# A change to a kernel

A Trainium2 kernel in Tile. Each change is traced through the code before it is run; then its result is given, and at the end why.

## The inputs

From the reference program:

~~~python
D_MODEL = 1024
BATCH = 1
SEQ = 512
DEPTH = 2
GRID_W = 64
N_HEADS = 16
HEAD_DIM = D_MODEL // N_HEADS
NA_ROWS = 8
NA_COLS = 16
NA_QCOLS = NA_COLS
NA_KCOLS = 2 * NA_COLS
GQA_KV_HEADS = 4
GQA_GROUP = N_HEADS // GQA_KV_HEADS
Q_BLOCK = 128
ROPE_THETA = 10000.0
ROPE_PAIRS = HEAD_DIM // 4
N_GROUPS = 4
EXPERTS_PER_GROUP = 8
N_EXPERTS = N_GROUPS * EXPERTS_PER_GROUP
TOP_K = 2
D_EXPERT = D_MODEL // 2
MOE_BLOCK = 128
N_MIXERS = 2
N_NA_LAYERS = (DEPTH + 1) // 2
N_GQA_LAYERS = DEPTH // 2
DEEPNORM_ALPHA = (2 * DEPTH) ** 0.25
DEEPNORM_BETA = (8 * DEPTH) ** -0.25
ADA_INIT = 0.2
LN_EPS = 1e-5
RMS_EPS = 1e-6
kernel_name = "hybrid_natten_gqa_hmoe_deepnorm"
_drawn_inputs = setup_inputs
def setup_inputs(seed: int = 0) -> dict:
    key = jax.random.key(seed)
    ks = jax.random.split(key, 20)
    f32 = jnp.float32
    D = D_MODEL
    inv = D ** -0.5
    kvd = GQA_KV_HEADS * HEAD_DIM
    def nrm(k, shape, scale):
        return jax.random.normal(k, shape, f32) * scale
    na_cols = jnp.concatenate([jnp.ones((2 * D,), f32), jnp.full((D,), DEEPNORM_BETA, f32)])
    gqa_cols = jnp.concatenate([jnp.ones((D + kvd,), f32), jnp.full((kvd,), DEEPNORM_BETA, f32)])
    return {
        "x": nrm(ks[0], (BATCH, SEQ, D), 1.0),
        "c": nrm(ks[1], (BATCH, D), 1.0),
        "ada_w": nrm(ks[2], (DEPTH, D, 6 * D), ADA_INIT * inv),
        "ada_b": nrm(ks[3], (DEPTH, 6 * D), 0.01),
        "ln_g": 1.0 + nrm(ks[4], (DEPTH, 2, D), 0.01),
        "ln_b": nrm(ks[5], (DEPTH, 2, D), 0.01),
        "na_w_qkv": nrm(ks[6], (N_NA_LAYERS, D, 3 * D), inv) * na_cols,
        "na_rpb": nrm(ks[7], (N_NA_LAYERS, N_HEADS, 2 * NA_ROWS - 1, 2 * NA_COLS - 1), 0.1),
        "na_w_o": nrm(ks[8], (N_NA_LAYERS, D, D), inv * DEEPNORM_BETA),
        "gqa_w_qkv": nrm(ks[9], (N_GQA_LAYERS, D, D + 2 * kvd), inv) * gqa_cols,
        "gqa_q_norm": 1.0 + nrm(ks[10], (N_GQA_LAYERS, HEAD_DIM), 0.01),
        "gqa_k_norm": 1.0 + nrm(ks[11], (N_GQA_LAYERS, HEAD_DIM), 0.01),
        "gqa_w_o": nrm(ks[12], (N_GQA_LAYERS, D, D), inv * DEEPNORM_BETA),
        "moe_w_group": nrm(ks[13], (DEPTH, D, N_GROUPS), inv),
        "moe_b_group": nrm(ks[14], (DEPTH, N_GROUPS), 0.01),
        "moe_w_expert": nrm(ks[15], (DEPTH, D, N_EXPERTS), inv),
        "moe_b_expert": nrm(ks[16], (DEPTH, N_EXPERTS), 0.01),
        "moe_w_gate": nrm(ks[17], (DEPTH, N_EXPERTS, D, D_EXPERT), inv),
        "moe_w_up": nrm(ks[18], (DEPTH, N_EXPERTS, D, D_EXPERT), inv),
        "moe_w_down": nrm(ks[19], (DEPTH, N_EXPERTS, D_EXPERT, D), (D_EXPERT ** -0.5) * DEEPNORM_BETA),
    }
def setup_inputs(seed=0):
    import zlib
    import numpy as np
    out = dict(_drawn_inputs(seed))
    spreads = {}
    factors = {'ada_b': 3.914,
     'na_rpb': 8.0,
     'gqa_q_norm': 26.347,
     'gqa_k_norm': 27.419,
     'moe_b_group': 6.971,
     'moe_b_expert': 6.032}
    for name, (base, spread) in spreads.items():
        noise = np.random.default_rng([zlib.crc32(name.encode()), seed]).standard_normal(out[name].shape)
        drawn = base * np.exp(spread * noise) if base else spread * noise
        out[name] = __import__('jax').numpy.asarray(drawn.astype(out[name].dtype))
    for name, factor in factors.items():
        out[name] = (out[name] * factor).astype(out[name].dtype)
    return out
~~~

## The kernel

This version passes the check below. Parts that the changes do not touch are left out, as marked.

~~~python
import numpy as np
from contextlib import ExitStack
import concourse.bass as bass
import concourse.tile as tile
from concourse import mybir
from concourse.bass import ds
F32 = mybir.dt.float32
F32R = mybir.dt.float32r
BF16 = mybir.dt.bfloat16
I32 = mybir.dt.int32
AF = mybir.ActivationFunctionType
OP = mybir.AluOpType
AX = mybir.AxisListType
PSUM = bass.MemoryType.PSUM
P = 128
D = 1024
S = 512
NT = S // P
KD = D // P
H = 16
HD = 64
E = 32
F = 512
CAP = 64
NITEM = 16
DEPTH = 2
ALPHA = (2 * DEPTH) ** 0.25
LN_EPS = 1e-5
RMS_EPS = 1e-6
BIG = 1.0e30
# ... lines 31 to 36 stand in the diff
    def __init__(self, ctx, tc, a, out, dbg=None):
# ... lines 38 to 43 stand in the diff
        self.held = [0, 0]
    def dump(self, name, ap):
        if name in self.dbg:
# ... lines 47 to 67 stand in the diff
                    add(("kv", c), a["wkv1"][c])
                for c in range(4):
                    add(("q1", c), a["wq1"][c])
            for h in range(2):
# ... lines 72 to 78 stand in the diff
                        for i in range(2):
                            add(("gu", l, 2 * j + i, n, kh), a["gu"][l, 2 * j + i, n, kh])
                for fh in range(2):
                    for i in range(2):
                        add(("dn", l, 2 * j + i, fh), a["dn"][l, 2 * j + i, fh])
            self.wend = getattr(self, "wend", []) + [len(wl)]
    def open_x(self, pool, l, n):
        self.wx, self.size = (pool, self.wend[l]), [NWB, n]
    def close_x(self):
        self.wx, self.size = None, [NWB, 0]
    def W(self, key):
        i = self.wpos[key]
        if key in self.wt:
# ... lines 92 to 101 stand in the diff
            self.held[n] += self.wi != i
            self.wi += 1
        return self.wt.pop(key)[0]
    def rstd(self, pool, v, n, eps, extra, tag, out=None):
        nc = self.nc
        t = pool.tile([P, n], F32, name=tag + "t", bufs=2)
        nc.vector.tensor_scalar(t, v, eps, None, op0=OP.add)
        r = pool.tile([P, n], F32, name=tag + "r", bufs=2)
        nc.scalar.activation(r, t, AF.Ln)
        nc.scalar.activation(r, r, AF.Exp, scale=-0.5)
# ... lines 112 to 118 left out
        out = r if out is None else out
        nc.vector.tensor_tensor(out, r, u, op=OP.mult)
        return out
    def mm(self, out, l, r, start, stop, **kw):
        self.nc.tensor.matmul(out, l, r, start=start, stop=stop, **kw)
    def tr(self, out, in_):
        self.nc.tensor.transpose(out, in_, self.ident)
    def act_table(self, name):
        self.tc.keep_in_program_order(self.nc.scalar.preload_act_table_set(name))
    def split(self, pool, src, shape, bufs):
        nc = self.nc
        h = pool.tile(list(shape), F32R, name="wh", bufs=bufs)
        lo = pool.tile(list(shape), F32R, name="wl", bufs=bufs)
        nc.scalar.activation(h, src, AF.Copy)
        nc.gpsimd.tensor_tensor(lo, src, h.bitcast(F32), op=OP.subtract)
# ... lines 134 to 140 stand in the diff
        self.close_x()
        def const(name, shape, pool=cst):
            t = pool.tile(list(shape), F32, name="c_" + name)
            nc.gpsimd.dma_start(t, a[name])
            return t
# ... lines 146 to 154 stand in the diff
        self.lnc = const("lnc", [P, DEPTH, 4, KD])
        self.mod = [cst.tile([P, F], F32, name=f"mod{l}") for l in range(DEPTH)]
        self.col = [cst.tile([P, 4, KD], F32, name=f"col{l}") for l in range(DEPTH)]
        self.late = False
        self.act_table("natural_log_exp_and_others")
        self.csil = cst.tile([P, KD], F32, name="csil")
        nc.scalar.activation(self.csil, self.cT, AF.Exp, scale=-1.0)
        nc.vector.tensor_scalar(self.csil, self.csil, 1.0, None, op0=OP.add)
        nc.vector.reciprocal(self.csil, self.csil)
        nc.vector.tensor_tensor(self.csil, self.cT, self.csil, op=OP.mult)
        self.cst = cst
        for l in range(DEPTH):
            self.layer(l)
    def late_consts(self):
        nc, a, cst = self.nc, self.a, self.cst
        self.iota64 = self.const("iota64", [P, CAP])
        self.iom = self.const("iom", [P, E])
        self.rb = [cst.tile([P, 36], F32, name=f"rb{l}") for l in range(DEPTH)]
        self.wr = [self.const(f"wr{l}", [P, KD, 36]) for l in range(DEPTH)]
        for l in range(DEPTH):
            nc.gpsimd.dma_start(self.rb[l], bcast(a[f"rb{l}"], [P, 36]))
        self.tri = cst.tile([P, P], BF16, name="trib")
# ... lines 177 to 179 left out
        self.ones = cst.tile([P, P], BF16, name="ones")
        nc.gpsimd.memset(self.ones, 1.0)
    def ada_cols(self, pool, mod, dst, js, tag):
        nc = self.nc
        pc = pool.tile([P, 4, NR], F32, name=tag)
        for i in range(4):
            self.mm(pc[:, i, :], mod[:, 128 * i:128 * i + 128], self.indc, True, True)
        for n, j, one in js:
            nc.vector.tensor_scalar(dst[:, n].rearrange("p (j i) -> p j i", j=2),
                                    pc[:, :, j:j + 2].rearrange("p i j -> p j i"), one, None, op0=OP.add)
    def row(self, ps, l, j):
# ... lines 191 to 197 stand in the diff
                s = self.csil[:, 4 * h + k:4 * h + k + 1]
                if h == 0 and k == 0:
# ... lines 200 to 208 stand in the diff
        g1 = pool.tile([P, D], F32, name="kd", bufs=1)
        for h in range(2):
            ps = pp.tile([P, F], F32, name="pj")
            self.row(ps, l, 4 + h)
            nc.vector.tensor_scalar(g1[:, 512 * h:512 * h + 512], ps, 1.0, None, op0=OP.add)
        for h in range(2):
            for kh in range(2):
                z = self.W(("wo", l, h, kh)).rearrange("p (k n) -> p k n", k=4)
                w[h, kh] = z
                nc.gpsimd.tensor_tensor(z, z, bcast(g1[:, None, 512 * h:512 * h + 512], [P, 4, F]), op=OP.mult)
        return w
    def fold_cols(self, out_s, out_b, g, b, sc, sh):
        nc = self.nc
# ... lines 222 to 238 stand in the diff
        V = qv.tile([P, NT, D], F32, name="V")
        V6 = qv.tile([P, NT - 1, D], F32, name="V6")
        QK = {(n, i): qv.tile([P, S], F32, name=f"qk{n}_{i}") for i in range(8) for n in range(2)}
        with tc.tile_pool(reuse_waits="tile", name="m0", bufs=1) as pool, tc.tile_pool(reuse_waits="tile", name="m0p", bufs=5, space=PSUM) as pp:
            Z = pool.tile([P, KD, 64], F32, name="Z")
            nc.gpsimd.memset(Z, 0.0)
            nc.vector.tensor_copy(Z[:, :, 32], self.csil)
            self.Zo = self.cst.tile([P, 64], F32, name="Zo")
            nc.gpsimd.memset(self.Zo, 0.0)
            nc.gpsimd.memset(self.Zo[:, 32:33], 1.0)
# ... lines 249 to 291 stand in the diff
                    for i in range(2):
                        wh, wl = self.split(pool, w[:, :, 128 * i:128 * i + 128], [P, 1024], 4)
                        wh, wl = (z.rearrange("p (k n) -> p k n", k=KD) for z in (wh, wl))
                        ps = pp.tile([P, S], F32, name="pj")
                        for k in range(KD):
                            self.mm(ps, wh[:, k], hH[:, k, :], k == 0, False)
                            self.mm(ps, wh[:, k], hL[:, k, :], False, False)
                            self.mm(ps, wl[:, k], hH[:, k, :], False, k == KD - 1)
                        q = QK[n, 2 * c + i]
                        if n == 0:
# ... lines 302 to 308 stand in the diff
            k0 = (0, 64, 192, 256)[b]
            ty = (0, 1, 1, 2)[b]
            po = rz = None
            for i in range(8):
                bi = pool.tile([P, 2, 256], F32, name="bias", bufs=3)
                nc.scalar.dma_start(bi, a["nab"][i, ty])
                if i % 4 == 0:
                    po = pp.tile([P, 4, P], F32, name="po", bufs=1)
                    rz = pool.tile([P, 4, 2], F32, name="rz", bufs=3)
                pr = pool.tile([P, 2, 256], F32, name="pr", bufs=4)
                s = pool.tile([P, 1, 2], F32, name="st", bufs=6)
                pss = [pp.tile([P, 256], F32, name="ps", bufs=3) for _ in range(2)]
                for h in range(2):
                    r = slice(64 * h, 64 * h + 64)
                    self.mm(pss[h], QK[0, i][r, 128 * b:128 * b + 128], QK[1, i][r, k0:k0 + 256], True, True)
                for h in range(2):
                    nc.vector.tensor_tensor_reduce(out=pr[:, h, :], in0=pss[h], in1=bi[:, h, :], scale=-1.0,
                                                   scalar=3.0e38, op0=OP.add, op1=OP.min, accum_out=s[:, 0, h:h + 1])
                for h in range(2):
                    nc.scalar.activation(pr[:, h, :], pr[:, h, :], AF.Exp, bias=s[:, 0, h:h + 1], scale=-1.0,
                                         accum_out=rz[:, i % 4, h:h + 1])
                pt = pp.tile([P, 2, 2, P], F32, name="pt")
                for h in range(2):
                    for kt in range(2):
                        self.tr(pt[:, h, kt, :], pr[:, h, 128 * kt:128 * kt + 128])
                t = pool.tile([P, 2, 2, P], F32, name="pts", bufs=3)
                nc.scalar.activation(t, pt, AF.Copy)
                for kt in range(2):
                    for h in range(2):
                        hs = slice(128 * i + 64 * h, 128 * i + 64 * h + 64)
                        vv = (V[:, kt, hs], V6[:, kt, hs], V6[:, 1 + kt, hs], V[:, 2 + kt, hs])[b]
                        self.mm(po[64 * h:64 * h + 64, i % 4, :], vv, t[:, h, kt, :], kt == 0, kt == 1)
# ... lines 341 to 343 left out
    def mixer1(self, st):
        nc, a, tc = self.nc, self.a, self.tc
        qv = st.enter_context(tc.tile_pool(reuse_waits="tile", name="qv1", bufs=1))
        kHL = [qv.tile([P, 4, S], F32R, name=n) for n in ("kHH", "kLL")]
        V = qv.tile([P, NT, 256], F32, name="V")
        qS = [qv.tile([P, NT, 4, P], F32R, name=f"qS{c}") for c in range(4)]
        with tc.tile_pool(reuse_waits="tile", name="m1", bufs=1) as pool, tc.tile_pool(reuse_waits="tile", name="m1p", bufs=3, space=PSUM) as pp:
            rt = pool.tile([P, 4, NT, HD], F32, name="rt")
            nc.gpsimd.dma_start(rt[:, 0:2], a["rope"])
            gn = pool.tile([P, 4, HD], F32, name="gn")
            for i in range(4):
                nc.gpsimd.dma_start(gn[:, i, :], bcast(a["gain"][i:i + 1], [P, HD]))
            for i in (2, 3, 0, 1):
                nc.gpsimd.tensor_tensor(rt[:, i], rt[:, i % 2], bcast(gn[:, i:i + 1, :], [P, NT, HD]), op=OP.mult)
            hH = pool.tile([P, KD, S], F32R, name="hTH")
# ... lines 359 to 365 stand in the diff
                for t in range(NT):
                    ts = slice(128 * t, 128 * t + 128)
                    ps = pp.tile([P, 4, HD], F32, name="pj")
                    po = ps.rearrange("p h d -> p (h d)")
                    for k in range(KD):
                        c = slice(256 * (k % 4), 256 * (k % 4) + 256)
                        wh, wl = hl[k // 4]
                        self.mm(po, hH[:, k, ts], wh[:, c], k == 0, False)
                        self.mm(po, hH[:, k, ts], wl[:, c], False, False)
                        self.mm(po, hL[:, k, ts], wh[:, c], False, k == KD - 1)
                    yield t, ps
            def rope(ps, t, which, ss):
                sq = pool.tile([P, 4, HD], F32, name="sq", bufs=1)
                nc.scalar.activation(sq, ps, AF.Square)
                nc.vector.tensor_reduce(ss[:, t, :], sq, axis=AX.X, op=OP.add)
                t1 = pool.tile([P, 4, HD], F32, name="t1", bufs=2)
                t2 = pool.tile([P, 4, HD], F32, name="t2", bufs=2)
                nc.vector.tensor_tensor(t1, ps, bcast(rt[:, 2 * which, t:t + 1, :], [P, 4, HD]), op=OP.mult)
# ... lines 384 to 386 left out
                for f in range(2):
                    nc.vector.tensor_tensor(tv[:, :, :, f, :], pv[:, :, :, 1 - f, :],
                                            bcast(sv[:, None, :, f, :], [P, 4, 2, 16]), op=OP.mult)
# ... lines 390 to 396 left out
            kk = {}
            for t, ps in proj(("kv", 0)):
                t1, t2 = rope(ps, t, 1, ss)
                kk[t] = pool.tile([P, 4, HD], F32, name="kk", bufs=4)
                nc.vector.tensor_tensor(kk[t], t1, t2, op=OP.add)
            r = root(ss, 1.0)
            for t in range(NT):
                nc.vector.tensor_tensor(kk[t], kk[t], bcast(r[:, t, :, None], [P, 4, HD]), op=OP.mult)
                kd = pool.tile([P, 2, 4, 2, HD], F32R, name="kd", bufs=1)
                for d in range(2):
                    nc.scalar.activation(kd[:, 0, :, d, :], kk[t], AF.Copy)
                nc.vector.tensor_tensor(kd[:, 1, :, 0, :], kk[t], kd[:, 0, :, 0, :].bitcast(F32), op=OP.subtract)
                nc.gpsimd.tensor_tensor(kd[:, 1, :, 1, :], kk[t], kd[:, 0, :, 1, :].bitcast(F32), op=OP.subtract)
                for n in range(2):
                    pt = pp.tile([P, 4, P], F32, name="pt")
                    for h in range(4):
                        self.tr(pt[:, h, :], kd[:, n, h].bitcast(F32))
                    if n:
                        nc.vector.tensor_copy(kHL[n][:, :, 128 * t:128 * t + 128], pt)
                    else:
                        nc.scalar.activation(kHL[n][:, :, 128 * t:128 * t + 128], pt, AF.Copy)
            for t, ps in proj(("kv", 1)):
                nc.scalar.activation(V[:, t, :], ps, AF.Copy)
            for c in range(4):
                ss = pool.tile([P, NT, 4], F32, name="ss", bufs=2)
                qq = {}
                for t, ps in proj(("q1", c)):
                    t1, t2 = rope(ps, t, 0, ss)
                    qq[t] = pool.tile([P, 4, HD], F32, name="kk", bufs=4)
                    nc.gpsimd.tensor_tensor(qq[t], t1, t2, op=OP.add)
                r = root(ss, HD ** -0.5)
                for t in range(NT):
                    nc.vector.tensor_tensor(qq[t], qq[t], bcast(r[:, t, :, None], [P, 4, HD]), op=OP.mult)
                    qd = pool.tile([P, 4, 2, HD], F32R, name="qd", bufs=2)
                    nc.scalar.activation(qd[:, :, 0, :], qq[t], AF.Copy)
                    nc.vector.tensor_tensor(qd[:, :, 1, :], qq[t], qd[:, :, 0, :].bitcast(F32), op=OP.subtract)
                    pt = pp.tile([P, 4, P], F32, name="pt")
                    for h in range(4):
                        self.tr(pt[:, h, :], qd[:, h].bitcast(F32))
                    nc.scalar.activation(qS[c][:, t], pt, AF.Copy)
            wo = self.load_wo(1, pool, pp)
            for h in range(2):
                pg = pp.tile([P, F], F32, name="pj")
                self.row(pg, 0, 16 + h)
                pb = pp.tile([P, F], F32, name="pj")
                self.row(pb, 0, 18 + h)
                for t in range(NT):
                    x = self.X[t][:, 512 * h:512 * h + 512]
                    nc.vector.tensor_tensor(x, x, pg, op=OP.mult)
                    nc.vector.tensor_tensor(x, x, pb, op=OP.add)
        def attention(t, pool, pp, oT):
            for i in range(2):
                PT = []
                rz = pool.tile([P, 4, 2], F32, name="rz", bufs=3)
                for x in range(2):
                    c = 2 * i + x
                    pT = pool.tile([P, NT, 4, P], F32, name="PT", bufs=3)
                    PT.append(pT)
                    for j in range(4):
                        ps = pp.tile([P, S], F32, name="ps", bufs=3)
                        for n in range(2):
                            self.mm(ps, qS[c][:, t, j, :], kHL[n][:, c, :], n == 0, n == 1)
                        s = pool.tile([P, 1], F32, name="st", bufs=6)
                        nc.vector.tensor_reduce(s[:, 0:1], ps, axis=AX.X, op=OP.max, negate=True)
                        pr = pool.tile([P, S], F32, name="pr", bufs=4)
                        nc.scalar.activation(pr, ps, AF.Exp, bias=s[:, 0:1], accum_out=rz[:, j, x:x + 1])
                        pt = pp.tile([P, NT, P], F32, name="pt")
                        for kt in range(NT):
                            self.tr(pt[:, kt, :], pr[:, 128 * kt:128 * kt + 128])
                        if j % 2:
                            nc.vector.tensor_copy(pT[:, :, j, :], pt)
                        else:
                            nc.scalar.activation(pT[:, :, j, :], pt, AF.Copy)
                po = pp.tile([P, 4, P], F32, name="po", bufs=1)
                for kt in range(NT):
                    for x in range(2):
                        c = 2 * i + x
                        self.mm(po[64 * x:64 * x + 64], V[:, kt, 64 * c:64 * c + 64], PT[x][:, kt], kt == 0, kt == 3)
                self.scaled(pool, pp, oT[:, 4 * i:4 * i + 4, :], po, rz)
        return attention, wo
    def scaled(self, pool, pp, dst, po, rz):
# ... lines 478 to 480 left out
        nc.vector.tensor_copy(e, bcast(rz[:, :, :, None], [P, 4, 2, 64]))
        pt = pp.tile([P, 4, P], F32, name="pt")
        for j in range(4):
            self.tr(pt[:, j, :], e[:, j].rearrange("p a b -> p (a b)"))
        r = pool.tile([P, 4, P], F32, name="rzb", bufs=1)
        nc.scalar.activation(r, pt, AF.Copy)
        nc.vector.tensor_tensor(dst, po, r, op=OP.mult)
    def layer(self, l):
        nc, a, tc, X = self.nc, self.a, self.tc, self.X
        st = ExitStack()
        attention, w = (self.mixer1 if l else self.mixer0)(st)
        with tc.tile_pool(reuse_waits="tile", name=f"wx{l}", bufs=NWX, side="right") as wx:
            self.open_x(wx, l, NWX)
            rs = ExitStack()
            wk = rs.enter_context(tc.tile_pool(reuse_waits="tile", name=f"wk{l}", bufs=1, side="right"))
            pp = rs.enter_context(tc.tile_pool(reuse_waits="tile", name=f"wkp{l}", bufs=2, space=PSUM))
            at = st.enter_context(tc.tile_pool(reuse_waits="tile", name=f"at{l}", bufs=1))
# ... lines 498 to 500 left out
            nc.vector.tensor_tensor(wr, self.wr[l], bcast(A2[:, 0, :, None], [P, KD, 36]), op=OP.mult)
            rb = wk.tile([P, 36], F32, name="rbs")
            ps = pp.tile([P, 36], F32, name="pt")
            for k in range(KD):
                self.mm(ps, bcast(A2[:, 1, k:k + 1], [P, P]), self.wr[l][:, k, :], k == 0, k == KD - 1)
            nc.vector.tensor_tensor(rb, ps, self.rb[l], op=OP.add)
            lg = wk.tile([P, NT, 36], F32, name="lg")
            def project(t, oT):
                for h in range(2):
                    pw = pp.tile([P, F], F32, name="pw")
                    for k in range(KD):
                        self.mm(pw, oT[:, k, :], w[h, k // 4][:, k % 4, :], k == 0, k == KD - 1)
                    x = X[t][:, 512 * h:512 * h + 512]
                    nc.vector.scalar_tensor_tensor(x, x, ALPHA, pw, op0=OP.mult, op1=OP.add)
                self.norm(wk, X[t])
                hx = wk.tile([P, KD, P], F32, name="hx", bufs=2)
                for g in range(2):
                    pt = pp.tile([P, 4, P], F32, name="pt")
                    for k in range(4):
                        self.tr(pt[:, k, :], X[t][:, 512 * g + 128 * k:512 * g + 128 * k + 128])
                    nc.scalar.activation(hx[:, 4 * g:4 * g + 4, :], pt, AF.Copy)
                pl = pp.tile([P, 36], F32, name="pt")
                for k in range(KD):
                    self.mm(pl, hx[:, k, :], wr[:, k, :], k == 0, k == KD - 1)
                nc.vector.tensor_tensor(lg[:, t, :], pl, rb, op=OP.add)
            oTs = []
            for t in range(NT):
                oTs.append(wk.tile([P, KD, P], F32, name="oT", bufs=2))
                attention(t, at, pp, oTs[t])
# ... lines 530 to 538 stand in the diff
            with tc.tile_pool(reuse_waits="tile", name=f"hp{l}", bufs=1) as hp:
                zH = [hp.tile([P, D], F32R, name=f"zH{t}") for t in range(NT)]
                zL = [hp.tile([P, D], F32R, name=f"zL{t}") for t in range(NT)]
                G2 = hp.tile([P, D], F32, name="G2")
                rt = {"pos": hp.tile([P, NT, E], F32, name="pos"), "gate": hp.tile([P, NT, E], F32, name="gate"),
                      "cnt": hp.tile([P, E], F32, name="cnt"), "nb": hp.tile([P, E], F32, name="nb"),
                      "tot": hp.tile([P, 1], I32, name="tot"), "A2": hp.tile([P, 2, KD], F32, name="A2x"),
                      "mv": hp.tile([P, NT, 2], F32, name="mvx"), "rs": hp.tile([P, 2, NT], F32, name="rsx")}
                nc.vector.tensor_copy(rt["A2"], A2)
                project(NT - 1, oTs[NT - 1])
                for t in (NT - 1,) + tuple(range(NT - 1)):
                    nc.scalar.activation(zH[t], X[t], AF.Copy)
                    nc.vector.tensor_tensor(zL[t], X[t], zH[t].bitcast(F32), op=OP.subtract)
                self.router(l, wk, pp, lg, rt)
                for h in range(2):
                    ps = pp.tile([P, F], F32, name="pw")
# ... lines 555 to 569 left out
    def norm(self, pool, z):
# ... lines 571 to 574 left out
        nc.vector.tensor_scalar(z, z, mv[:, 0:1], r, op0=OP.subtract, op1=OP.mult)
    def router(self, l, pool, pp, lg, rt):
# ... lines 577 to 582 left out
        iom4 = bcast(self.iom[:, None, 0:4], [P, NT, 4])
        iom32 = bcast(self.iom[:, None, :], [P, NT, E])
        def first(x, iom, m, w):
            b = lambda v: bcast(v[:, :, None], [P, NT, w])
            o = tl(NT, w)
            nc.vector.tensor_reduce(m, x, axis=AX.X, op=OP.max)
            nc.vector.tensor_tensor(o, x, b(m), op=OP.is_equal)
            nc.vector.tensor_tensor(o, o, iom, op=OP.mult)
            ix = tl(NT)
            nc.vector.tensor_reduce(ix, o, axis=AX.X, op=OP.min)
            nc.vector.tensor_tensor(o, iom, b(ix), op=OP.is_equal)
            return o
        gm = tl(NT)
        og = first(g4, iom4, gm, 4)
        nc.vector.tensor_scalar(og, og, 1.0, BIG, op0=OP.subtract, op1=OP.mult)
        le = tl(NT, E)
        nc.vector.tensor_tensor(le.rearrange("p t (g e) -> p t g e", g=4),
                                lg[:, :, 4:36].rearrange("p t (g e) -> p t g e", g=4),
                                bcast(og[:, :, :, None], [P, NT, 4, 8]), op=OP.add)
        m1, m2 = tl(NT), tl(NT)
        M0 = first(le, iom32, m1, E)
        nc.vector.scalar_tensor_tensor(le, M0, -2.0 * BIG, le, op0=OP.mult, op1=OP.add)
        M1 = first(le, iom32, m2, E)
        M = pool.tile([P, NT, E], BF16, name="Mb")
        nc.vector.tensor_tensor(M, M0, M1, op=OP.add)
        pr = pp.tile([P, 5, E], F32, name="pt")
        for t in (NT,) + tuple(range(NT)):
            for s in range(min(t, NT - 1) + 1):
                self.mm(pr[:, t, :], self.tri if s == t else self.ones, M[:, s, :], s == 0, s == min(t, NT - 1))
        nc.vector.scalar_tensor_tensor(rt["pos"], pr[:, 0:NT, :], 1.0, M, op0=OP.add, op1=OP.mult)
        nc.vector.tensor_scalar(rt["pos"], rt["pos"], 1.0, None, op0=OP.subtract)
# ... lines 614 to 618 left out
        nc.vector.tensor_reduce(rt["nb"], nb, axis=AX.X, op=OP.add)
        tot = tl(1)
        nc.vector.tensor_reduce(tot, rt["nb"], axis=AX.X, op=OP.add)
        nc.vector.tensor_copy(rt["tot"], tot)
        eg = tl(NT, 4)
        nc.vector.tensor_tensor(eg, g4, bcast(gm[:, :, None], [P, NT, 4]), op=OP.subtract)
        nc.scalar.activation(eg, eg, AF.Exp)
        e1 = tl(NT)
        nc.vector.tensor_tensor(e1, m2, m1, op=OP.subtract)
        nc.scalar.activation(e1, e1, AF.Exp)
        zg = tl(NT)
        nc.vector.tensor_reduce(zg, eg, axis=AX.X, op=OP.add)
# ... lines 631 to 636 left out
        nc.vector.tensor_tensor(M0, M0, bcast(ga[:, :, None], [P, NT, E]), op=OP.mult)
        nc.vector.tensor_tensor(M1, M1, bcast(gb[:, :, None], [P, NT, E]), op=OP.mult)
        nc.vector.tensor_tensor(rt["gate"], M0, M1, op=OP.add)
    def overflow(self, l, zH, zL, G2, rt):
        nc, a, X, tc = self.nc, self.a, self.X, self.tc
        rv = nc.values_load(rt["tot"][0:1, 0:1], min_val=0, max_val=NITEM)
        with tc.If(rv > 0), tc.tile_pool(reuse_waits="tile", name=f"ov{l}", bufs=1) as pool, tc.tile_pool(reuse_waits="tile", name=f"ovp{l}", bufs=1, space=PSUM) as pp:
            off = pool.tile([P, E], F32, name="off")
            sh = pool.tile([P, 2, 64], F32, name="sh")
            nc.vector.memset(sh, 0.0)
            nc.vector.tensor_copy(sh[:, 0, 32:64], rt["nb"])
            for i, d in enumerate((1, 2, 4, 8, 16)):
                nc.vector.tensor_tensor(sh[:, (i + 1) % 2, 32:64], sh[:, i % 2, 32:64],
                                        sh[:, i % 2, 32 - d:64 - d], op=OP.add)
            nc.vector.tensor_tensor(off, sh[:, 1, 32:64], rt["nb"], op=OP.subtract)
            io = self.iota64
            c1, c2, df = (pool.tile([P, NITEM, E], F32, name=f"c{i}") for i in range(3))
            nc.vector.tensor_tensor(df, bcast(io[:, 0:NITEM, None], [P, NITEM, E]),
                                    bcast(off[:, None, :], [P, NITEM, E]), op=OP.subtract)
            nc.vector.tensor_scalar(c1, df, 0.0, None, op0=OP.is_ge)
            nc.vector.tensor_tensor(c2, df, bcast(rt["nb"][:, None, :], [P, NITEM, E]), op=OP.is_lt)
            nc.vector.tensor_tensor(c1, c1, c2, op=OP.mult)
            nc.vector.tensor_scalar(df, df, float(CAP), float(CAP), op0=OP.mult, op1=OP.add)
            nc.vector.tensor_tensor(df, df, c1, op=OP.mult)
            sub = pool.tile([P, NITEM], F32, name="sub")
            nc.vector.tensor_reduce(sub, df, axis=AX.X, op=OP.add)
            nc.vector.tensor_tensor(c2, c1, bcast(io[:, None, 0:E], [P, NITEM, E]), op=OP.mult)
            ef = pool.tile([P, NITEM], F32, name="ef")
            nc.vector.tensor_reduce(ef, c2, axis=AX.X, op=OP.add)
            ei = pool.tile([P, NITEM], I32, name="ei")
            nc.vector.tensor_copy(ei, ef)
            with tc.For_i(0, rv, 1) as it:
                es = nc.sync.value_load(ei[0:1, ds(it, 1)], min_val=0, max_val=E - 1)
                cs = pool.tile([P, E], F32, name="cs")
                nc.vector.tensor_copy(cs, c1[:, ds(it, 1), :].rearrange("p a e -> p (a e)"))
                so = pool.tile([P, 1], F32, name="so")
                nc.vector.tensor_copy(so, sub[:, ds(it, 1)])
                csb = bcast(cs[:, None, :], [P, NT, E])
# ... lines 675 to 678 left out
                nc.vector.tensor_reduce(pe, tm, axis=AX.X, op=OP.add)
                nc.vector.tensor_scalar(pe, pe, so, None, op0=OP.subtract)
                nc.vector.tensor_tensor(tm, rt["gate"], csb, op=OP.mult)
                nc.vector.tensor_reduce(ge, tm, axis=AX.X, op=OP.add)
                oh = pool.tile([P, NT, CAP], F32R, name="oh")
                nc.vector.tensor_tensor(oh, bcast(io[:, None, :], [P, NT, CAP]),
                                        bcast(pe[:, :, None], [P, NT, CAP]), op=OP.is_equal)
                xT = pool.tile([P, KD, CAP], F32, name="xTo")
                pg = pp.tile([P, KD, CAP], F32, name="gc")
                for k in range(KD):
                    for t in range(NT):
                        for x, hh in ((0, zH), (1, zL)):
                            self.mm(pg[:, k, :], hh[t][:, 128 * k:128 * k + 128], oh[:, t, :],
# ... lines 692 to 696 left out
                for n in range(2):
                    gu[n] = pp.tile([CAP, F], F32, name=f"gu{n}")
                    for kh in range(2):
                        w = pool.tile([P, 4, F], F32, name="ow")
                        nc.sync.dma_start(w, a["gu"][l, ds(es, 1), n, kh].rearrange("a p (k n) -> (a p) k n", k=4))
                        for k in range(4):
                            self.mm(gu[n], xT[:, 4 * kh + k, :], w[:, k, :], kh == 0 and k == 0, kh == 1 and k == 3)
                h = pool.tile([CAP, F], F32, name="h")
# ... lines 705 to 711 left out
                pd = pp.tile([CAP, 2, F], F32, name="pd")
                for fh in range(2):
                    w = pool.tile([P, 2, D], F32, name="ow")
                    nc.sync.dma_start(w, a["dn"][l, ds(es, 1), fh].rearrange("a p (k n) -> (a p) k n", k=2))
                    for f in range(2):
                        for x in range(2):
                            self.mm(pd[:, x, :], hT[:, 2 * fh + f, :], w[:, f, 512 * x:512 * x + 512],
                                    fh == 0 and f == 0, fh == 1 and f == 1)
                psl = pp.tile([CAP, 4], F32, name="tp")
                for t in range(NT):
                    self.mm(psl[:, 0:1], oh[:, t, :].bitcast(F32), ge[:, t:t + 1], t == 0, t == NT - 1)
                gs = pool.tile([CAP, 1], F32, name="gs")
                nc.vector.tensor_copy(gs, psl[:, 0:1])
                y = pool.tile([CAP, D], F32, name="y")
                nc.vector.scalar_tensor_tensor(y, pd.rearrange("p a n -> p (a n)"), gs, G2[0:CAP],
                                               op0=OP.mult, op1=OP.mult)
                pt = pp.tile([CAP, NT, P], F32, name="tp")
                for t in range(NT):
                    self.tr(pt[:, t, :], oh[:, t, :].bitcast(F32))
                ot = pool.tile([CAP, NT, P], F32, name="OTo")
                nc.vector.tensor_copy(ot, pt)
                for t in range(NT):
                    for x in range(2):
                        pc = pp.tile([P, F], F32, name="gc")
                        self.mm(pc, ot[:, t, :], y[:, 512 * x:512 * x + 512], True, True)
                        xs = X[t][:, 512 * x:512 * x + 512]
                        nc.vector.tensor_tensor(xs, xs, pc, op=OP.add)
            tick = pool.tile([P, 1], F32, name="tick")
            nc.scalar.activation(tick, X[0][:, 0:1], AF.Copy)
            self.act_table("natural_log_exp_and_others")
            for t in range(NT):
                self.stats(pool, X[t], rt["mv"][:, t, :])
            self.scales(pool, rt)
    def moe(self, l, zH, zL, G2, rt):
        nc, a, X, tc = self.nc, self.a, self.X, self.tc
        NQ = E // 4
        with tc.tile_pool(reuse_waits="tile", name=f"mo{l}", bufs=2) as pool, tc.tile_pool(reuse_waits="tile", name=f"mop{l}", bufs=1, space=PSUM) as pp:
            OH, xT, OT, GS, YH, YL = {}, {}, {}, {}, {}, {}
            def onehot(q):
                OH[q] = pool.tile([P, NT, 4, CAP], F32R, name="OH")
                nc.vector.tensor_tensor(OH[q], bcast(self.iota64[:, None, None, :], [P, NT, 4, CAP]),
                                        bcast(rt["pos"][:, :, 4 * q:4 * q + 4, None], [P, NT, 4, CAP]), op=OP.is_equal)
            def gather(q):
                xT[q] = pool.tile([P, KD, 256], F32, name="xT")
                oh = OH[q].rearrange("p t e s -> p t (e s)")
                for kk in range(KD // 2):
                    ps = pp.tile([P, 2, 256], F32, name="gc", bufs=2)
                    for k2 in range(2):
                        k = 2 * kk + k2
# ... lines 761 to 771 left out
            def slots(q):
                oh = OH[q].rearrange("p t e s -> p t (e s)").bitcast(F32)
                for i in range(2):
                    j = 2 * q + i
                    pt = pp.tile([P, NT, P], F32, name="tp", bufs=2)
# ... lines 777 to 804 left out
            def expert_pair(j, mid):
                q, o = j // 2, 128 * (j % 2)
                gu = []
                for n in range(2):
                    g = pp.tile([P, F], F32, name=f"gu{n}")
                    gu.append(g)
                    for kh in range(2):
                        w = [self.W(("gu", l, 2 * j + i, n, kh)).rearrange("p (k n) -> p k n", k=4) for i in range(2)]
                        for k in range(4):
                            kk = 4 * kh + k
# ... lines 815 to 821 left out
                pt = pp.tile([P, 4, P], F32, name="tp", bufs=2)
# ... lines 823 to 864 left out
        with tc.tile_pool(reuse_waits="tile", name=f"fi{l}", bufs=4) as pool, tc.tile_pool(reuse_waits="tile", name=f"fip{l}", bufs=4, space=PSUM) as pp:
# ... lines 866 to 969 left out
~~~

## The check

Each version is built for the chip and then run in the instruction-level simulator with its race detector on. The run must end, and the outputs must be finite and agree with the reference within bounds. A version can fail by a data race, a semaphore race, a deadlock, NaN or inf, wrong values, a read of memory that it has not written, or a refusal by the build. The simulator fills memory that was never written with NaN and refuses most reads of bytes that still belong to an earlier tile. Tile gives a tile its slot at its first write; tiles of one tag take their slots in the order in which the code first writes them, while other ready work may be reordered; a deadlock over slots is found when the kernel is built.

## Change 1, to the kernel above

~~~diff
--- before.py
+++ after.py
@@ -31,6 +31,8 @@
 NWB = 5
 NWX = 4
 NR = 20
+VADA = (1, 2, 2)
+QADA = (1,) * 8
 def bcast(ap, shape):
     return ap.to_broadcast(shape)
 class Trunk:
@@ -38,6 +40,11 @@
         self.ctx, self.tc, self.nc, self.a, self.out = ctx, tc, tc.nc, a, out
         self.dbg = dbg or {}
         self.wl = []
+        rest = [(0, j) for j in range(4, 12)] + [(1, j) for j in range(12)]
+        take = lambda n: [rest.pop(0) for _ in range(n)]
+        self.vada = [take(n) for n in VADA]
+        self.qada = [take(n) for n in QADA]
+        self.pada = rest
         self.wi = 0
         self.wt = {}
         self.wpos = {}
@@ -47,21 +54,32 @@
             self.nc.gpsimd.dma_start(self.dbg[name], ap)
     def plan(self):
         a, wl = self.a, self.wl
-        def add(key, ap):
+        def add(key, ap, dst=None):
             self.wpos[key] = len(wl)
-            wl.append((key, ap))
-        def ada(l, js):
+            wl.append((key, ap, dst))
+        def ada(l, *js):
             for j in js:
                 for h in range(2):
                     add(("ada", l, j, h), a["ada"][l, j, h])
-        ada(0, range(0, 4))
-        for h in range(2):
-            for kh in range(2):
-                add(("v", h, kh), a["wv"][h, kh])
+        def xs(h):
+            for t in range(NT):
+                c = slice(512 * h, 512 * h + 512)
+                add(("x", t, h), a["x"][t][:, c], self.X[t][:, c])
+        ada(0, 0)
+        xs(0)
+        ada(0, 2)
+        add(("v", 0, 0), a["wv"][0, 0])
+        xs(1)
+        ada(0, 1, 3)
+        for v, js in zip(((0, 1), (1, 0), (1, 1)), self.vada):
+            add(("v", *v), a["wv"][v])
+            for z in js:
+                ada(*z)
         for c in range(4):
             for n in range(2):
                 add(("qk", n, c), a["wqk"][n, c])
-                ada(0, (4 + 2 * c + n,))
+                for z in self.qada[2 * c + n]:
+                    ada(*z)
         for l in range(DEPTH):
             if l:
                 for c in range(2):
@@ -72,7 +90,8 @@
                 for kh in range(2):
                     add(("wo", l, h, kh), a["wo"][l, h, kh])
             if l == 0:
-                ada(1, range(12))
+                for z in self.pada:
+                    ada(*z)
             for j in range(E // 2):
                 for n in range(2):
                     for kh in range(2):
@@ -92,10 +111,14 @@
             self.held[self.wt[key][1]] -= 1
         while self.wi < len(self.wl):
             fit = [n for n in (1, 0) if self.held[n] < self.size[n] and (n == 0 or self.wi < self.wx[1])]
-            if not fit:
+            if not fit and self.wl[self.wi][2] is None:
                 break
+            k, ap, t = self.wl[self.wi]
+            if t is not None:
+                self.nc.sync.dma_start(t, ap)
+                self.wi += 1
+                continue
             n = fit[0]
-            k, ap = self.wl[self.wi]
             t = (self.wx[0] if n else self.wpool).tile([P, 2048], F32, name="wx" if n else "wt")
             self.nc.sync.dma_start(t, ap)
             self.wt[k] = (t, n)
@@ -134,7 +157,6 @@
         return h, lo
     def run(self):
         tc, nc, ctx, a = self.tc, self.nc, self.ctx, self.a
-        self.plan()
         cst = ctx.enter_context(tc.tile_pool(name="cst", bufs=1))
         self.wpool = ctx.enter_context(tc.tile_pool(name="wp", bufs=NWB))
         ctx.enter_context(tc.manual_schedule(engines={mybir.EngineType.SP}))
@@ -146,9 +168,8 @@
         self.const = const
         self.X = []
         for t in range(NT):
-            x = cst.tile([P, D], F32, name=f"X{t}")
-            nc.sync.dma_start(x, a["x"][t])
-            self.X.append(x)
+            self.X.append(cst.tile([P, D], F32, name=f"X{t}"))
+        self.plan()
         self.ident = const("ident", [P, P])
         self.cT = const("c", [P, KD])
         self.indc = const("indc", [P, NR])
@@ -191,7 +212,7 @@
         self.mm(ps, bcast(self.indc[:, j:j + 1], [P, P]), self.mod[l], True, True)
     def dve_ada(self, pool, pp, l, j):
         nc = self.nc
-        acc = pool.tile([P, F], F32, name="dacc", bufs=2)
+        acc = pool.tile([P, F], F32, name="dacc", bufs=4)
         for h in range(2):
             w = self.W(("ada", l, j, h)).rearrange("p (k n) -> p k n", k=4)
             for k in range(4):
@@ -200,9 +221,17 @@
                     nc.vector.tensor_scalar(acc, w[:, k, :], s, None, op0=OP.mult)
                 else:
                     nc.vector.scalar_tensor_tensor(acc, w[:, k, :], s, acc, op0=OP.mult, op1=OP.add)
-        ps = pp.tile([32, F], F32, name="pt", bufs=2)
-        self.mm(ps, self.Zo[:, 32 - j:64 - j], acc, True, True)
-        nc.vector.tensor_tensor(self.mod[l][0:32], self.mod[l][0:32], ps, op=OP.add)
+        self.accs.append((j, acc))
+        if len(self.accs) == 4:
+            self.flush(pp, l)
+    def flush(self, pp, l):
+        n = 32 * len(self.accs)
+        if n:
+            ps = pp.tile([P, F], F32, name="pt", bufs=2)
+            for i, (j, acc) in enumerate(self.accs):
+                self.mm(ps[32 * i:32 * i + 32], self.Zo[:, 32 - j:64 - j], acc, True, True, tile_position=(0, 32 * i))
+            self.nc.vector.tensor_tensor(self.mod[l][0:n], self.mod[l][0:n], ps[0:n], op=OP.add)
+        self.accs = []
     def load_wo(self, l, pool, pp):
         nc = self.nc
         w = {}
@@ -222,17 +251,18 @@
         nc.vector.tensor_tensor(out_s, g, sc, op=OP.mult)
         nc.vector.tensor_tensor(out_b, b, sc, op=OP.mult)
         nc.vector.tensor_tensor(out_b, out_b, sh, op=OP.add)
-    def make_hT(self, hH, hL, sc, sh, pool, pp):
+    def transp(self, k, pp, tag):
+        ps = pp.tile([P, S], F32, name=tag, **({"bufs": 2} if tag == "pt" else {}))
+        for t in range(NT):
+            self.tr(ps[:, 128 * t:128 * t + 128], self.X[t][:, 128 * k:128 * k + 128])
+        return ps
+    def put_hT(self, k, ps, hH, hL, sc, sh, pool):
         nc = self.nc
-        for k in range(KD):
-            ps = pp.tile([P, S], F32, name="pj")
-            for t in range(NT):
-                self.tr(ps[:, 128 * t:128 * t + 128], self.X[t][:, 128 * k:128 * k + 128])
-            f = pool.tile([P, S], F32, name="hf", bufs=2)
-            nc.scalar.activation(f, ps, AF.Identity, scale=sc[:, k:k + 1], bias=sh[:, k:k + 1])
-            nc.vector.tensor_copy(hH[:, k, :], f)
-            eng = nc.gpsimd if k % 2 else nc.vector
-            eng.tensor_tensor(hL[:, k, :], f, hH[:, k, :].bitcast(F32), op=OP.subtract)
+        nc.scalar.activation(hH[:, k, :], ps, AF.Identity, scale=sc[:, k:k + 1], bias=sh[:, k:k + 1])
+        f = pool.tile([P, S], F32, name="hf", bufs=2)
+        nc.vector.tensor_scalar(f, ps, sc[:, k:k + 1], sh[:, k:k + 1], op0=OP.mult, op1=OP.add)
+        eng = nc.gpsimd if k % 2 else nc.vector
+        eng.tensor_tensor(hL[:, k, :], f, hH[:, k, :].bitcast(F32), op=OP.subtract)
     def mixer0(self, st):
         nc, a, tc = self.nc, self.a, self.tc
         qv = st.enter_context(tc.tile_pool(reuse_waits="tile", name="qv0", bufs=1))
@@ -249,43 +279,64 @@
             for l in range(DEPTH):
                 nc.gpsimd.memset(self.mod[l], 0.0)
                 nc.gpsimd.dma_start(self.mod[l][0:NR], a["adab"][l])
-            modA = pool.tile([P, F], F32, name="modA")
-            pada = pp.tile([P, F], F32, name="pada", bufs=1)
-            for j in range(4):
-                for h in range(2):
-                    w = self.W(("ada", 0, j, h)).rearrange("p (k n) -> p k n", k=4)
-                    for k in range(4):
-                        self.mm(pada[32 * k:32 * k + 32], Z[:, 4 * h + k, 32 - j:64 - j], w[:, k, :],
-                                start=(j == 0 and h == 0), stop=(j == 3 and h == 1), tile_position=(0, 32 * k))
-            nc.vector.tensor_copy(modA, pada)
-            nc.vector.tensor_tensor(modA[0:32], modA[0:32], self.mod[0][0:32], op=OP.add)
             c1 = pool.tile([P, 2, KD], F32, name="c1")
-            self.ada_cols(pp, modA, c1, ((0, 2, 1.0), (1, 0, 0.0)), "pj")
             hH = pool.tile([P, KD, S], F32R, name="hTH")
             hL = pool.tile([P, KD, S], F32R, name="hTL")
-            self.make_hT(hH, hL, c1[:, 0], c1[:, 1], pool, pp)
+            def first(g):
+                modA = pool.tile([P, F], F32, name="modA", bufs=2)
+                ps = pp.tile([P, F], F32, name="pada", bufs=1)
+                x = {}
+                for j in (g, 2 + g):
+                    for h in range(2):
+                        w = self.W(("ada", 0, j, h)).rearrange("p (k n) -> p k n", k=4)
+                        for k in range(4):
+                            self.mm(ps[32 * k:32 * k + 32], Z[:, 4 * h + k, 32 - j:64 - j], w[:, k, :],
+                                    start=(j == g and h == 0), stop=(j == 2 + g and h == 1), tile_position=(0, 32 * k))
+                    if j == g:
+                        for k in range(4 * g, 4 * g + 4):
+                            x[k] = self.transp(k, pp, "pt" if g else "pj")
+                            if g:
+                                break
+                nc.vector.tensor_copy(modA, ps)
+                nc.vector.tensor_tensor(modA[0:32], modA[0:32], self.mod[0][0:32], op=OP.add)
+                pc = pp.tile([P, 4, NR], F32, name="pt", bufs=2)
+                for i in range(4):
+                    self.mm(pc[:, i, :], modA[:, 128 * i:128 * i + 128], self.indc, True, True)
+                k4 = slice(4 * g, 4 * g + 4)
+                nc.vector.tensor_scalar(c1[:, 0, k4], pc[:, :, 2 + g], 1.0, None, op0=OP.add)
+                nc.vector.tensor_copy(c1[:, 1, k4], pc[:, :, g])
+                for k in range(4 * g, 4 * g + 4):
+                    self.put_hT(k, x[k] if k in x else self.transp(k, pp, "pt"), hH, hL, c1[:, 0], c1[:, 1], pool)
+            self.accs = []
+            first(0)
             self.late_consts()
-            for h in range(2):
-                acc = [pp.tile([P, S], F32, name="pj") for _ in range(NT)]
-                for kh in range(2):
-                    w = self.W(("v", h, kh))
-                    for kk in range(2):
-                        wh, wl = self.split(pool, w[:, 1024 * kk:1024 * kk + 1024], [P, 1024], 4)
-                        for k2 in range(2):
-                            k = 4 * kh + 2 * kk + k2
-                            c = slice(512 * k2, 512 * k2 + 512)
-                            for t in range(NT):
-                                ts = slice(128 * t, 128 * t + 128)
-                                self.mm(acc[t], hH[:, k, ts], wh[:, c], k == 0, False)
-                                self.mm(acc[t], hH[:, k, ts], wl[:, c], False, False)
-                                self.mm(acc[t], hL[:, k, ts], wh[:, c], False, k == KD - 1)
-                c = slice(512 * h, 512 * h + 512)
-                for t in range(NT):
-                    nc.vector.tensor_copy(V[:, t, c], acc[t])
-                    if t < NT - 1:
-                        nc.scalar.activation(V6[0:64, t, c], acc[t][64:128], AF.Copy)
-                    if t:
-                        nc.scalar.activation(V6[64:128, t - 1, c], acc[t][0:64], AF.Copy)
+            vs = [((0, 0), ())] + list(zip(((0, 1), (1, 0), (1, 1)), self.vada))
+            for (h, kh), js in vs:
+                if kh == 0:
+                    acc = [pp.tile([P, S], F32, name="pj") for _ in range(NT)]
+                w = self.W(("v", h, kh))
+                for kk in range(2):
+                    wh, wl = self.split(pool, w[:, 1024 * kk:1024 * kk + 1024], [P, 1024], 4)
+                    for k2 in range(2):
+                        k = 4 * kh + 2 * kk + k2
+                        c = slice(512 * k2, 512 * k2 + 512)
+                        for t in range(NT):
+                            ts = slice(128 * t, 128 * t + 128)
+                            self.mm(acc[t], hH[:, k, ts], wh[:, c], k == 0, False)
+                            self.mm(acc[t], hH[:, k, ts], wl[:, c], False, False)
+                            self.mm(acc[t], hL[:, k, ts], wh[:, c], False, k == KD - 1)
+                if (h, kh) == (0, 0):
+                    first(1)
+                if kh:
+                    c = slice(512 * h, 512 * h + 512)
+                    for t in range(NT):
+                        nc.vector.tensor_copy(V[:, t, c], acc[t])
+                        if t < NT - 1:
+                            nc.scalar.activation(V6[0:64, t, c], acc[t][64:128], AF.Copy)
+                        if t:
+                            nc.scalar.activation(V6[64:128, t - 1, c], acc[t][0:64], AF.Copy)
+                for z in js:
+                    self.dve_ada(pool, pp, *z)
             for c in range(4):
                 for n in range(2):
                     w = self.W(("qk", n, c)).rearrange("p (k n) -> p k n", k=KD)
@@ -302,7 +353,9 @@
                             nc.vector.tensor_scalar(q, ps, HD ** -0.5, None, op0=OP.mult)
                         else:
                             nc.scalar.activation(q, ps, AF.Copy)
-                    self.dve_ada(pool, pp, 0, 4 + 2 * c + n)
+                    for z in self.qada[2 * c + n]:
+                        self.dve_ada(pool, pp, *z)
+            self.flush(pp, 1)
             self.ada_cols(pp, self.mod[0], self.col[0], ((2, 8, 1.0), (3, 6, 0.0)), "pj")
             wo = self.load_wo(0, pool, pp)
         def attention(b, pool, pp, oT):
@@ -359,7 +412,8 @@
             hL = pool.tile([P, KD, S], F32R, name="hTL")
             c1 = pool.tile([P, 2, KD], F32, name="c1")
             self.fold_cols(c1[:, 0], c1[:, 1], self.lnc[:, 0, 2], self.lnc[:, 0, 3], self.col[1][:, 0], self.col[1][:, 1])
-            self.make_hT(hH, hL, c1[:, 0], c1[:, 1], pool, pp)
+            for k in range(KD):
+                self.put_hT(k, self.transp(k, pp, "pj"), hH, hL, c1[:, 0], c1[:, 1], pool)
             def proj(key):
                 w = self.W(key)
                 hl = [self.split(pool, w[:, 1024 * x:1024 * x + 1024], [P, 1024], 4) for x in range(2)]
@@ -530,9 +584,11 @@
                 if t:
                     project(t - 1, oTs[t - 1])
                 if l == 0:
-                    for j in range(3 * t, 3 * t + 3):
-                        self.dve_ada(at, pp, 1, j)
+                    n = len(self.pada)
+                    for z in self.pada[n * t // NT:n * (t + 1) // NT]:
+                        self.dve_ada(at, pp, *z)
                     if t == NT - 1:
+                        self.flush(pp, 1)
                         self.ada_cols(pp, self.mod[1], self.col[1],
                                       ((0, 2, 1.0), (1, 0, 0.0), (2, 8, 1.0), (3, 6, 0.0)), "pt")
             st.close()
~~~

### Trace

1. The hunks in diff order.
 - Constants: `VADA = (1, 2, 2)`, `QADA = (1,) * 8`.
 - `__init__`: `rest` is split into `vada`, `qada`, `pada`.
 - `plan`: new load order; X halves become entries with a `dst`.
 - `W`: `dst` entries are issued without a slot.
 - `run`: X tiles are created before `self.plan()`.
 - `dve_ada`: tag `dacc` goes from 2 to 4 buffers; results are kept in `self.accs`.
 - `flush`: a `pt` PSUM tile of 128 partitions, up to four column tiles, one add.
 - `transp`/`put_hT` replace `make_hT`; `hf` is now written by VectorE.
 - `mixer0`: `first(g)` with `modA` bufs=2, `pada` bufs=1, `pc` in `pt`; the V loop is regrouped; `flush(pp, 1)` at the end.
 - `mixer1`: loop over `transp`/`put_hT`.
 - `layer`: slices of `pada`, then a flush.

2. Split of the ada chunks. `rest` has 8 + 12 = 20 entries. `vada` takes (0,4); (0,5),(0,6); (0,7),(0,8). `qada` takes (0,9),(0,10),(0,11),(1,0)...(1,4). `pada` is (1,5)...(1,11), 7 entries. Slices `n * t // NT` are 0:1, 1:3, 3:5, 5:7, so all seven are covered.

3. Does a flush mix layers? Groups of four are 0:{4,5,6,7}, 0:{8,9,10,11}, 1:{0,1,2,3}, then (1,4) alone through `self.flush(pp, 1)`. In `layer`, 1:{5,6,7,8}, then {9,10,11} by the final flush, n = 96. Each group has one layer and the right `l`. `self.accs = []` runs before the first `dve_ada`.

4. Flush arithmetic. `self.Zo[:, 32 - j:64 - j]` has its column of ones at index j, so row 32i+j of `ps` is the partition sum of `acc`, and the other rows of the quadrant are zero. `mod[l]` now holds values in all four quadrants. Does `indc` sum them? The old `modA` held four partial sums at 32k+j and was read through the same `indc`, so the four rows are added. `mod[l]` was memset over all 128 partitions before. `ps[0:96]` reads only written quadrants. Each start clears its own bank × quadrant, as the Trainium skill's PSUM page states, so the four groups do not clear each other.

5. Load order against use. The plan is ada0, x half 0, ada2, v00, x half 1, ada1, ada3, v01, (0,4), v10, (0,5), (0,6), v11, (0,7), (0,8), then qk each with one chunk. Code order: `first(0)` takes ada j=0 and 2, v00 follows, `first(1)` takes 1 and 3, then v01 and its js. They match. On the first `W`, five slots go to ada0 h0, h1, ada2 h0, h1 and v00; both X halves pass without a slot, and the queue stops at ada1. `transp` reads X only after two `W` calls, so its writers precede it. With `self.wx` None, `size[1]` is 0 and `self.wx[1]` is not evaluated.

6. PSUM in `m0p`: `pj` 5 + `pt` 2 + `pada` 1 = 8 banks. In `first(0)`, four `pj` tiles wait for `c1`, which needs `pada` and `pc`: no cycle. In `first(1)`, four `pj` tiles are the open `acc`; `x[4]` and `pc` take both `pt` slots. `put_hT(4)` needs only `pc`, then k=5 takes the slot of `pc` and k=6 that of `x[4]`. Nothing waits on a later reader.

7. Data of hT. For (0,0), k runs 0..3, written by `first(0)`; k 4..7 are written by `first(1)` before v01. `pc[:, :, 2 + g]` plus 1 is the scale of chunk g and `pc[:, :, g]` the shift. `put_hT` has VectorE take one PSUM input with pointer scalars, which is legal; `hL` is the residual of a separately rounded `f`, an fp32-level difference. `dacc` tile five is written only after the flush that reads tiles one to four, so four buffers suffice.

8. Space in SBUF while `m0` is open, per partition. Growth there is `modA` +2048 and `dacc` +4096, 6144 bytes. Is there room? Visible `cst` tiles: X 16384, mod 4096, wr 2304, lnc 256, col 256, ident 512, c and csil 64, indc 80, iota64 256, iom 128, rb 288, trib 256, ones 256, Zo 256: 25392. The left-out constant lines can only add.

9. `wp`: 5 × 8192 = 40960. `qv0`: V 16384, V6 12288, sixteen QK tiles × 2048 = 32768, together 61440.

10. `m0` after: Z 2048, modA 2 × 2048 = 4096, c1 64, hTH 16384, hTL 16384, hf 4096, wh 4 × 4096 = 16384, wl 16384, dacc 4 × 2048 = 8192, kd (`g1` in `load_wo`) 4096. Sum 88128.

11. Total: 25392 + 40960 + 61440 + 88128 = 215920 bytes. The Trainium skill's SBUF page gives 224 KiB active less 16 KiB for the DMA-descriptor scratch, about 208 KiB = 212992 bytes. The excess is 2928 bytes. Before the change it was 209776, which fits with 3216 to spare. So the passing version agrees with the limit, and the growth of 6144 crosses it.

12. Is the limit perhaps higher? The `m1` stage of the passing kernel gives a check: `cst` 25392, `wp` 40960, `qv1` 16384 + 4096 + 32768 = 53248, `m1` about 92224 (rt 4096, gn 1024, hT 32768, c1 64, hf 4096, wh/wl 32768, sq 1024, t1/t2 4096, kk 4096, kd 4096, qd 4096). That is 211824 plus small `ss` tiles, still under 212992. It is tuned close to 208 KiB and never over. Gpsimd DMAs are in use, so the scratch is needed.

13. Can any `m0` tile share bytes? All tags have different names in one pool, and `qv0`, `wp` and `cst` remain open around it. No pool is shrunk in the diff. The `at0` pool also grows by 4096, beside `wx0` and `wk0`; its total depends on left-out router tiles.

14. Weighing. Order, slots, PSUM banks and arithmetic close. The one fault found is space: tags `modA` and `dacc` push the `m0` stage about 2.9 KB past the usable partition, on every schedule and before any simulation. The remaining doubt is the exact usable size, given only as about 208 KiB. The forecast is a refusal by the build for lack of SBUF space.

Verdict before the run: the build refuses it (chance of passing: 23 in 100).

### Result

The version was refused by the build.

~~~text
ValueError: Not enough space for pool "m0" with 86.0625 kb per partition, max_allocated=0 in MemoryType.SB. There was 83 kb per partition left
  Pool allocated at kernel.py:272
  line 1019, in kernel: trunk(tc, aps, out)
  line 946, in trunk: with ExitStack() as ctx:
~~~

## Trying a fix

Step 11 found it: step 10's 88128 bytes are the message's 86.0625 kb for `m0`, against 83 kb left, so 3.0625 kb too much. Sharing `modA` with `dacc` frees 4 kb. Step 13's `at0` growth is likely too large as well; flushing per block needs only two buffers there.

~~~diff
--- before.py
+++ after.py
@@ -211,7 +211,7 @@
     def row(self, ps, l, j):
         self.mm(ps, bcast(self.indc[:, j:j + 1], [P, P]), self.mod[l], True, True)
-    def dve_ada(self, pool, pp, l, j):
+    def dve_ada(self, pool, pp, l, j, bufs=4):
         nc = self.nc
-        acc = pool.tile([P, F], F32, name="dacc", bufs=4)
+        acc = pool.tile([P, F], F32, name="dacc", bufs=bufs)
         for h in range(2):
             w = self.W(("ada", l, j, h)).rearrange("p (k n) -> p k n", k=4)
@@ -284,5 +284,5 @@
             hL = pool.tile([P, KD, S], F32R, name="hTL")
             def first(g):
-                modA = pool.tile([P, F], F32, name="modA", bufs=2)
+                modA = pool.tile([P, F], F32, name="dacc", bufs=4)
                 ps = pp.tile([P, F], F32, name="pada", bufs=1)
                 x = {}
@@ -587,7 +587,7 @@
                     n = len(self.pada)
                     for z in self.pada[n * t // NT:n * (t + 1) // NT]:
-                        self.dve_ada(at, pp, *z)
+                        self.dve_ada(at, pp, *z, bufs=2)
+                    self.flush(pp, 1)
                     if t == NT - 1:
-                        self.flush(pp, 1)
                         self.ada_cols(pp, self.mod[1], self.col[1],
                                       ((0, 2, 1.0), (1, 0, 0.0), (2, 8, 1.0), (3, 6, 0.0)), "pt")
~~~

`m0` falls to 82.0625 kb, under 83. Both `modA` tiles are last read before the first `dve_ada`, so the four accumulators find their slots. Slices of `pada` hold at most two chunks and each block flushes them, so `at0` keeps its old two `dacc` buffers. The remaining risk is a fault hidden behind the refusal, in PSUM slots or the new load order; the traced order shows none. Chance of passing: 82 in 100.

The patched version passed the check.

The run confirms that the patched version fits and computes correctly; it was not run on a chip. The patch cures the fault, and batches of four stay in `m0`. In `layer` the groups shrink to one or two chunks, four flushes instead of two. That hunk answers a guess resting on left-out tiles: no run tested it alone, so its need is not proven.

## Why change 1 failed

The deciding rule is the message's: a pool must fit in what is left of each partition beside the pools still open. The budget behind it, about 208 KiB, comes from the Trainium skill's SBUF page. Before the change `m0` needed 81984 bytes, 80.0625 kb, and that smaller total protected these lines beside the same `cst`, `wp` and `qv0`.

On a chip. The build refuses this version, so no program exists and nothing reaches a chip.

The trace in hindsight. The forecast of the trace was right. Steps 10 and 11 decided it and hold: the sum for `m0` agrees with the message to the byte. Step 11's excess of 2928 rests on the page's "about 208 KiB" and on the visible constants. The printed 83 kb, if exact, gives 3136, so rounding or an unseen constant may account for 208 bytes.

The result settles step 12's doubt about a higher limit. Step 13's remark that `at0` grows by 4096 follows from the printed `dacc` line; only that stage's total rests on left-out tiles, and whether that pool would have fitted was not run. The patched version does not have this growth.

Step 5 ends the first `W` one load too early. The line `self.held[n] += self.wi != i` does not count the tile being asked for, so that call also issues ada1 h0, which waits for a free slot, and stops at ada1 h1. The order of loads and uses is the same, and the forecast does not rest on it.

To carry over. When a change raises `bufs`, adds a tag or enlarges a tile in SBUF, in a kernel already near the usable 208 KiB, add up in bytes every tag of the pool, including tiles that helpers such as `load_wo` take from it, beside every pool still open.
